# A change to a kernel

A Trainium2 kernel in raw Bass. Each change is traced through the code before it is run; then its result is given, and at the end why.

## The inputs

From the reference program:

~~~python
D_MODEL = 2048
BATCH = 1
SEQ = 256
DEPTH = 1
DEC_BATCH = 1
DEC_SEQ = 256
PAST_LEN = 128
RET_HEADS = 8
RET_DK = 128
RET_DV = 128
RET_QK = RET_HEADS * RET_DK
RET_WIDTH = RET_HEADS * RET_DV
CHUNK = 128
DIFF_HEADS = 8
DIFF_DQK = 64
DIFF_DV = 128
DIFF_QK = DIFF_HEADS * 2 * DIFF_DQK
DIFF_WIDTH = DIFF_HEADS * DIFF_DV
Q_BLOCK = 128
MIX_WIDTH = RET_WIDTH + DIFF_WIDTH
P_IN = 2 * RET_QK + 2 * RET_WIDTH + 2 * DIFF_QK + DIFF_WIDTH
PEER_HEADS = 8
PEER_NKEYS = 128
PEER_N = PEER_NKEYS * PEER_NKEYS
PEER_QDIM = 256
PEER_TOPK = 16
TOKEN_BLOCK = 128
EPS = 1e-6
kernel_name = "hybrid_retention_diffattn_peer_encoder"
_drawn_inputs = setup_inputs
def setup_inputs(seed: int = 0) -> dict:
    key = jax.random.key(seed)
    ks = jax.random.split(key, 32)
    f32 = jnp.float32
    nrm = lambda k, shape, s: jax.random.normal(k, shape, f32) * s
    base_logit = jnp.log(2.0 ** (5.0 + jnp.arange(RET_HEADS, dtype=f32)) - 1.0)
    return {
        "x_prompt": nrm(ks[0], (BATCH, SEQ, D_MODEL), 1.0),
        "x_sample": nrm(ks[1], (DEC_BATCH, DEC_SEQ, D_MODEL), 1.0),
        "c_prompt": nrm(ks[2], (BATCH, D_MODEL), 1.0),
        "c_sample": nrm(ks[3], (DEC_BATCH, D_MODEL), 1.0),
        "ada_w": nrm(ks[4], (DEPTH, D_MODEL, 6 * D_MODEL), 0.5 * D_MODEL ** -0.5),
        "ada_b": nrm(ks[5], (DEPTH, 6 * D_MODEL), 0.02),
        "mix_pre_w": 1.0 + nrm(ks[6], (DEPTH, D_MODEL), 0.02),
        "mix_post_w": 1.0 + nrm(ks[7], (DEPTH, D_MODEL), 0.02),
        "ffn_pre_w": 1.0 + nrm(ks[8], (DEPTH, D_MODEL), 0.02),
        "ffn_post_w": 1.0 + nrm(ks[9], (DEPTH, D_MODEL), 0.02),
        "w_in": nrm(ks[10], (DEPTH, D_MODEL, P_IN), D_MODEL ** -0.5),
        "w_out": nrm(ks[11], (DEPTH, MIX_WIDTH, D_MODEL), MIX_WIDTH ** -0.5),
        "ret_decay_fwd": base_logit[None] + nrm(ks[12], (DEPTH, RET_HEADS), 0.1),
        "ret_decay_bwd": base_logit[None] + nrm(ks[13], (DEPTH, RET_HEADS), 0.1),
        "ret_gn_w": 1.0 + nrm(ks[14], (DEPTH, RET_WIDTH), 0.02),
        "diff_lambda_q1": nrm(ks[15], (DEPTH, DIFF_DQK), 0.1),
        "diff_lambda_k1": nrm(ks[16], (DEPTH, DIFF_DQK), 0.1),
        "diff_lambda_q2": nrm(ks[17], (DEPTH, DIFF_DQK), 0.1),
        "diff_lambda_k2": nrm(ks[18], (DEPTH, DIFF_DQK), 0.1),
        "diff_subln_w": 1.0 + nrm(ks[19], (DEPTH, DIFF_DV), 0.02),
        "peer_w_query": nrm(ks[20], (DEPTH, D_MODEL, PEER_HEADS * PEER_QDIM), D_MODEL ** -0.5),
        "peer_sub_keys": nrm(ks[21], (DEPTH, PEER_HEADS, 2, PEER_NKEYS, PEER_QDIM // 2), (PEER_QDIM // 2) ** -0.5),
        "peer_u": nrm(ks[22], (DEPTH, PEER_N, D_MODEL), D_MODEL ** -0.5),
        "peer_v": nrm(ks[23], (DEPTH, PEER_N, D_MODEL), D_MODEL ** -0.5),
    }
def setup_inputs(seed=0):
    import zlib
    import numpy as np
    out = dict(_drawn_inputs(seed))
    spreads = {}
    factors = {'ffn_post_w': 8.0, 'ret_gn_w': 2.908}
    for name, (base, spread) in spreads.items():
        noise = np.random.default_rng([zlib.crc32(name.encode()), seed]).standard_normal(out[name].shape)
        drawn = base * np.exp(spread * noise) if base else spread * noise
        out[name] = __import__('jax').numpy.asarray(drawn.astype(out[name].dtype))
    for name, factor in factors.items():
        out[name] = (out[name] * factor).astype(out[name].dtype)
    return out
~~~

## The kernel

This version passes the check below. Parts that the changes do not touch are left out, as marked.

~~~python
import math
import numpy as np
P = 128
D = 2048
KD = D // P
SEQ = 256
GROUPS = 2
TPG = SEQ // P
NT = GROUPS * TPG
T = NT * P
HEADS = 8
DQK = 64
MODS = 6
NB = 512
ADA_BLOCKS = 2 * D // NB
LATE = 3 * KD
HEAD_COLS = LATE // 8
# ... lines 18 to 23 stand in the diff
LAM_INIT = 0.8 - 0.6 * math.exp(-0.3 * 0)
PEER_HEADS = 8
NKEYS = 128
TOPK = 16
SLOTS = PEER_HEADS * TOPK
WOC = 256
# ... lines 30 to 34 left out
ND = T - P - XT
# ... lines 36 to 40 left out
RAW = 3
# ... lines 42 to 74 left out
def build_program(nc, x, ct, c_rows, ada_w, ada_wt, ada_b, rows, w_t, w_v, w_o, w_q, keys_t, decay, lams, post1, pre2, post2,
# ... lines 76 to 80 left out
    ALU, ACT, AX = mybir.AluOpType, mybir.ActivationFunctionType, mybir.AxisListType.X
    ds = bass.ds
    with ExitStack() as ctx:
# ... lines 84 to 88 left out
        sizes = [NT * D, NT * D, NT * D, 14336]
        arena = sbuf("arena", [P, sum(sizes)])
        X0, H0, M0, W0 = (sum(sizes[:n]) for n in range(4))
        big_x, big_h, big_m, big_w = (arena[:, a:a + n] for a, n in zip((X0, H0, M0, W0), sizes))
        small = sbuf("small", [P, 11264])
        def placed(name, at, shape, dtype=f32):
            return nc.alloc_sbuf_tensor_at("sb_" + name, shape, dtype, offset=base + 4 * at)
        def rounded(name, at, shape):
            return placed(name, at, shape, f32r)
        ret_out = sbuf("ret_out", [P, 8 * P])
        tops = sbuf("tops", [P, PIECE])
# ... lines 100 to 105 stand in the diff
        w_raw = placed("w_raw", W0, [P, 2, WT])
        w_high = rounded("w_high", W0 + 2 * WT, [P, 2, WT])
        w_low = rounded("w_low", W0 + 4 * WT, [P, 2, WT])
        mix_out_sb = big_w[:, 6 * WT:6 * WT + 2 * T].rearrange("p (w t) -> p w t", w=2)
        o_sb = big_h[:, :].rearrange("p (t d) -> p t d", t=NT)
        mix_t = big_m[:, :].rearrange("p (k t) -> p k t", k=KD)
        def carver(arena):
            at = [0]
            def take(n):
                at[0] += n
                assert at[0] <= arena.shape[1], at[0]
                return arena[:, at[0] - n:at[0]]
            return take
        take = carver(small)
# ... lines 120 to 122 left out
        gate = take(NT * P).rearrange("p (t c) -> p t c", t=NT)
# ... lines 124 to 137 left out
        silu_r, silu_re = (small[0:GROUPS * KD, a:a + P] for a in (4096, 4096 + P))
        silu_b = big_x[:, 0:GROUPS * D].rearrange("p (g d) -> p g d", g=GROUPS)
        col_ring = big_x[:, GROUPS * D:GROUPS * D + 4 * PIECE].rearrange("p (r d) -> p r d", r=4)
# ... lines 141 to 148 stand in the diff
        raw_ring = placed("raw_ring", X0 + LOOP, [P, RAW, D])
        raw_lo = rounded("raw_lo", X0 + LOOP, [P, RAW, D])
        h2a = o_sb[:, 0, :]
# ... lines 152 to 165 left out
        take = carver(placed("route_a", at, [P, D // 2]))
# ... lines 167 to 172 left out
        take = carver(placed("kept", at, [P, 512]))
        eidx_a = take(SLOTS).bitcast(u32)
        gates_a = take(SLOTS)
        eidx_x = take(XSLOTS).bitcast(u32)
# ... lines 177 to 183 stand in the diff
        w_hi = rounded("w_hi", at, [P, S8 + 2, ND])
        w_lo = rounded("w_lo", at + (S8 + 2) * ND, [P, S8 + 2, ND])
        early_w = placed("early_w", at + (S8 + 2) * ND, [P, S8 + 2, ND])
        stage = [placed(f"stage{n}", a, [P, NKEYS, STAGE]) for n, a in enumerate((at, M0))]
        take = carver(placed("route_b", at, [P, 7 * D // 2]))
# ... lines 189 to 214 left out
        take = carver(tiny)
        ss_x = take(8)
        rstd_x = take(8)
        nt_a, nt_b, nt_y = take(8), take(8), take(8)
# ... lines 219 to 225 left out
        bn6 = take(NT * 6).rearrange("p (t s) -> p t s", t=NT)
        mv = take(NT * 2).rearrange("p (t s) -> p t s", t=NT)
# ... lines 228 to 233 stand in the diff
        dif_ss = take(4)
        sub_w = take(1)
        late_all = take(SLOTS)
        mod_cols = late_all[:, 0:GROUPS * LATE].rearrange("p (g c) -> p g c", g=GROUPS)
# ... lines 238 to 240 left out
        take = carver(ret_out)
# ... lines 242 to 248 stand in the diff
        def bank(i):
            return psum[:, i * NB:(i + 1) * NB]
        names = """consts rows_in x_in cols_in sumsq silu_e silu colsT cols_ev a1_cols lg_e lam_e lg_rdy
            silu_rows silu_out silu_in col_in0 col_in1 col_in2 col_in3 col_a col_used late_cols late_t late_row late_out bias_in silu_w gate2_cols gate2_t gate2_bias gate2_row gate2_out
# ... lines 253 to 259 stand in the diff
            gr_in0 gr_in1 gr_in2 gr_used hid_gelu hid_w fin_in last_in pick_x yt_done sq_done zs y y_out
            dve pool spare""".split()
        S = {n: semaphore("s_" + n) for n in names}
        block = ctx.enter_context(nc.Block())
        def wait(eng, name, value):
            if not isinstance(value, int) or value > 0:
                eng.wait_ge(S[name], value)
        def wait_alone(eng, name, value):
            wait(eng, name, value)
            eng.sem_inc(S["spare"], 1)
        PRE1, GN, SUB = 4 * KD, 5 * KD, 5 * KD + HEADS
# ... lines 271 to 274 left out
        def _(sp):
            sp.dma_start(silu_c, ct).then_inc(S["consts"], 16)
            sp.dma_start(silu_r, c_rows).then_inc(S["consts"], 16)
            sp.dma_start(ident[:, :], ident_c).then_inc(S["consts"], 16)
            sp.dma_start(iota[:, :], iota_c).then_inc(S["consts"], 16)
            sp.dma_start(lg_all, decay.partition_broadcast(P)).then_inc(S["rows_in"], 16)
            sp.dma_start(lam_in, lams.partition_broadcast(P)).then_inc(S["rows_in"], 16)
            sp.dma_start(cols_in[MOD_ROWS:MOD_ROWS + KD + HEADS + 1, :], rows).then_inc(S["cols_in"], 16)
            def ada_load(n, r):
                sp.dma_start(ada_ring[r], ada_w[ds(n, 1)].rearrange("a p k n -> p (a k) n")).then_inc(S[f"ada_in{r}"], 16)
                sp.dma_start(bias_rows[:, r, :], ada_b[:, ds(n * NB, NB)].partition_broadcast(GROUPS)).then_inc(S[f"ada_in{r}"], 16)
# ... lines 286 to 313 left out
            def col_load(h, n):
                if not (isinstance(h, int) and h == 0 and n < 4):
                    wait(sp, "col_used", h * PIECES + n - 3)
                sp.dma_start(col_ring[:, n % 4, :], ada_wt[ds(h * HEAD_COLS + n // 2, 1), :, n % 2, :].rearrange("a p k -> p (a k)"))\
                    .then_inc(S[f"col_in{n % 4}"], 16)
            def mix_store(a):
                sp.wait_ge(S["out_te"], 2 * a + 2)
                for w in range(2):
                    sp.dma_start(mix_d[w, ds(a, 1)].rearrange("a p t -> p (a t)"), mix_out_sb[:, w, :]).then_inc(S["mix_out"], 16)
            def head_loads(h, first=False, second=False, last=False):
                for n in range(8):
                    if n == 0 and not first:
                        wait(sp, "dif_sd", 4 * (h - 1))
                        sp.dma_start(alibi, alibi_c[ds(h - 1, 1)].rearrange("a p t k -> p (a t) k")).then_inc(S["alibi_in"], 16)
# ... lines 328 to 337 left out
                piece_load(0, n)
# ... lines 339 to 344 stand in the diff
            sp.wait_ge(S["silu_in"], 32)
            head_loads(0, first=True)
            head_loads(1, second=True)
            with sp.Fori(2, HEADS - 1) as h:
                head_loads(h)
# ... lines 350 to 411 stand in the diff
            def unit_load(k):
# ... lines 413 to 433 stand in the diff
            for n in range(6, 2 * PEER_HEADS):
                sp.wait_ge(S["q_mm"], n - 3)
                query_load(n)
# ... lines 437 to 502 left out
        def _(pe):
# ... lines 504 to 529 left out
            def split_products(b, parts, start, stop):
                (a_hi, a_lo), (b_hi, b_lo) = parts
                mm(b, a_hi, b_hi, start=start, stop=False)
                mm(b, a_hi, b_lo, start=False, stop=False)
                return mm(b, a_lo, b_hi, start=False, stop=stop)
# ... lines 535 to 558 left out
                    pe.sem_inc(S["proj"], 1)
            def ret_scores(a, g):
                wait(pe, "proj_ev", 8 * a + 2)
                wait(pe, "out_te", 2 * (a - 1) + g + 1)
                for s in range(TPG):
                    last = mm(bank(4 + g)[:, s * SEQ:(s + 1) * SEQ], k_t[:, (g * TPG + s) * P:(g * TPG + s + 1) * P],
                              q_t[:, g * SEQ:(g + 1) * SEQ], start=True, stop=True)
                last.then_inc(S["ret_s"], 1)
# ... lines 567 to 596 left out
            def dif_values(a, u):
# ... lines 598 to 607 left out
            def out_transposes(a, w):
# ... lines 609 to 617 left out
            def head_step(h, a):
# ... lines 619 to 643 left out
            head_step(0, None)
# ... lines 645 to 683 stand in the diff
                if n < 2:
# ... lines 685 to 692 left out
            def key_scores(hd):
                for m in range(2):
                    wait(pe, "q_ev", 2 * hd + m + 1)
                    wait(pe, "sc_dve", 2 * (hd - 2) + m + 1)
                    for t in range(NT):
# ... lines 698 to 704 stand in the diff
                if hd:
# ... lines 706 to 712 left out
            def up_product(k, b, i, place, r):
# ... lines 714 to 717 left out
                if i < 2 * KD:
                    kk, part = i // 2, h2_lo if i % 2 else h2_hi
# ... lines 720 to 725 left out
                kk = i - 2 * KD
# ... lines 727 to 807 left out
        def _(act):
# ... lines 809 to 831 left out
            def decay_exp(a):
                act.wait_ge(S["dlog"], a + 1)
                wait(act, "ret_pd", 2 * a)
                acti(decay_tab, decay_log, ACT.Exp).then_inc(S["dtab"], 1)
# ... lines 836 to 853 left out
            def soft_exp(a, u):
                wait(act, "dif_m", 4 * a + u // TPG * TPG + 2)
                for m in range(2):
                    last = acti(soft[:, u, m, :], soft[:, u, m, :], ACT.Exp, bias=nmax[:, u, m:m + 1],
                                accum_out=esum[:, u, m:m + 1])
                last.then_inc(S["dif_e"], 1)
            def attn_evacuate(a, u):
                wait(act, "dif_t", 4 * a + u + 1)
                wait(act, "dif_v", 4 * (a - 1) + u + 1)
                acti(attn_t[:, u, :, :], bank(4 + u % 2)[:, 0:SEQ].rearrange("p (s q) -> p s q", s=TPG), ACT.Copy)\
                    .then_inc(S["dif_te"], 1)
            def dif_square(a, u):
                wait(act, "dif_v", 4 * a + u + 1)
                acti(soft[:, u, 0, 0:P], bank(6 + u % 2)[:, 0:P], ACT.Square, accum_out=dif_ss[:, u:u + 1])\
                    .then_inc(S["dif_sq"], 1)
            def out_evacuate(a, w):
# ... lines 870 to 872 left out
                scale = sub_w if w else cols[:, ds(GN + a, 1)]
                acti(mix_out_sb[:, w, :], bank(4 + w), ACT.Copy, scale=scale).then_inc(S["out_te"], 1)
            def head_step(h, a, last=False):
# ... lines 876 to 914 left out
            head_step(0, None)
            head_step(1, 0)
# ... lines 917 to 968 stand in the diff
                acti(qt_sb[:, m, :], bank(m), ACT.Copy).then_inc(S["q_ev"], 1)
            def unit_high(k):
                wait(act, f"un_in{k % RAW}", 16 * (k // RAW + 1))
                wait(act, "un_half", k - 1)
                wait(act, "un_lo", k - 1)
                acti(raw_hi[:, k % 2, :], raw_ring[:, k % RAW, :], ACT.Copy).then_inc(S["un_hi"], 1)
            def up_gelu(k, b):
# ... lines 976 to 978 left out
                acti(kept(b) if b < EARLY else gelu_sb[:, b % 2, :], bank(b % 2)[:, 0:ND], ACT.Gelu).then_inc(S["gelu"], 1)
            def w_high_part(b):
                wait(act, "gated", b + 1)
                acti(w_hi[:, slot_of(b), :], kept(b) if b < EARLY else gelu_sb[:, b % 2, :], ACT.Copy).then_inc(S["w_hi"], 1)
# ... lines 983 to 1044 left out
        def _(dve):
            vec = nc.vector
            chain = [0]
            def link(ins):
                chain[0] += 1
                ins.then_inc(S["dve"], 1)
                dve.wait_ge(S["dve"], chain[0])
# ... lines 1052 to 1060 left out
            def rsqrt(link, out_, v, y, a):
                link(vec.tensor_scalar(a.bitcast(i32), v.bitcast(i32), 1, None, ALU.logical_shift_right))
                link(vec.tensor_scalar(y.bitcast(i32), a.bitcast(i32), -1.0, float(RSQRT_MAGIC), ALU.mult, ALU.add))
                for n in range(3):
                    link(vec.scalar_tensor_tensor(a, y, -0.5, y, ALU.mult, ALU.mult))
                    link(vec.scalar_tensor_tensor(a, a, 1.0, v, ALU.mult, ALU.mult))
                    link(vec.scalar_tensor_tensor(out_ if n == 2 else y, a, 1.5, y, ALU.add, ALU.mult))
# ... lines 1068 to 1141 left out
            def ret_decay(a, g, link):
                wait(dve, "ret_s", 2 * a + g + 1)
                wait(dve, "dtab", a + 1)
                wait(dve, "ret_v", 2 * (a - 1) + g + 1)
                for s in range(TPG):
                    last = vec.tensor_tensor(ret_p[:, g, s, :], bank(4 + g)[:, s * SEQ:(s + 1) * SEQ],
                                             decay_tab[:, P * (1 - s):P * (1 - s) + SEQ], ALU.mult)
                last.then_inc(S["ret_pd"], 1)
# ... lines 1150 to 1159 left out
            def dif_combine(a, u, link):
                wait(dve, "dif_e", 4 * a + u + 1)
                wait(dve, "dif_t", 4 * (a - 1) + u + 1)
                link(vec.reciprocal(coef[:, u, :], esum[:, u, :]))
                vec.tensor_scalar(coef[:, u, 1:2], coef[:, u, 1:2], lam[:, 0:1], None, ALU.mult)
                link(vec.tensor_scalar(attn[:, u, :], soft[:, u, 0, :], coef[:, u, 0:1], None, ALU.mult))
                vec.scalar_tensor_tensor(attn[:, u, :], soft[:, u, 1, :], coef[:, u, 1:2], attn[:, u, :], ALU.mult, ALU.add)\
                    .then_inc(S["dif_c"], 1)
# ... lines 1168 to 1196 left out
                vec.tensor_tensor(gate[:, t, :], e_g[:, t, :], bank(t)[:, P:2 * P], ALU.mult).then_inc(S["gate"], 1)
            def late_piece(n, w, silu, place, part, used):
# ... lines 1199 to 1204 left out
                vec.tensor_tensor_reduce(out=w, in0=w, in1=silu[1], scale=1.0, scalar=0.0, op0=ALU.mult, op1=ALU.add,
                                         accum_out=mod_part[:, half, 1, c:c + 1]).then_inc(S["col_used"], 1)
            def late_pieces(h, pieces):
                for n in pieces:
                    half, place = n % 2, n % 4
# ... lines 1210 to 1215 left out
            def head_step(h, a, link):
# ... lines 1217 to 1246 left out
            def plain(ins, alone=False):
# ... lines 1248 to 1252 left out
            with dve.Fori(2, HEADS) as h:
                c = Chain(chain[0] - 2 * PER_HEAD, h, PER_HEAD)
                head_step(h, h - 1, c)
# ... lines 1256 to 1311 stand in the diff
                link(last)
# ... lines 1313 to 1468 left out
            for t in range(NT):
# ... lines 1470 to 1474 left out
                wait(dve, "y", t - RAW + 1)
                vec.tensor_tensor(z, y, gate2_sb[t // TPG], ALU.mult).then_inc(S["zs"], 1)
# ... lines 1477 to 1479 left out
                vec.scalar_tensor_tensor(last_x[t], z, nt_y[:, 4 + t:5 + t], last_x[t], ALU.mult, ALU.add).then_inc(S["y"], 1)
        @block.gpsimd
        def _(pool):
            with pool.Fori(0, HEADS) as h:
                for n in range(8):
                    wait(pool, "w_high", 8 * h + n + 1)
# ... lines 1486 to 1496 stand in the diff
                ins.then_inc(S["pool"], 1)
                pool.wait_ge(S["pool"], steps[0])
# ... lines 1499 to 1573 left out
    mod_d = nc.dram_tensor("mod_scratch", (GROUPS, MODS * D), mybir.dt.float32).ap()
    silu_d = nc.dram_tensor("silu_scratch", (GROUPS, D), mybir.dt.float32).ap()
    mix_d = nc.dram_tensor("mix_scratch", (2, HEADS, P, T), mybir.dt.float32).ap()
    g_d = nc.dram_tensor("table_scratch", (NSTAGE, P, NKEYS * STAGE), mybir.dt.float32).ap()
    x1_d = nc.dram_tensor("x1_scratch", (T, D), mybir.dt.float32).ap()
# ... lines 1579 to 1581 left out
~~~

## The check

Each version is built for the chip and then run in the instruction-level simulator with its race detector on. The run must end, and the outputs must be finite and agree with the reference within bounds. A version can fail by a data race, a semaphore race, a deadlock, NaN or inf, wrong values, a read of memory that it has not written, or a refusal by the build. The simulator fills memory that was never written with NaN and refuses most reads of bytes that still belong to an earlier tile.

## Change 1, to the kernel above

~~~diff
--- before.py
+++ after.py
@@ -18,6 +18,7 @@
 PIECE = D // 2
 PIECES = 2 * HEAD_COLS
 LAST_PIECES = 2 * KD
+PER_BLOCK = 5
 WT = KD * P
 WV = KD // 4 * 3 * P
 EPS = 1e-6
@@ -100,6 +101,7 @@
         ident = sbuf("ident", [P, P])
         cols = sbuf("cols", [P, 96])
         tiny = sbuf("tiny", [P, 512])
+        SM = sum(sizes)
         x_sb = big_x[:, :].rearrange("p (t d) -> p t d", t=NT)
         h_hi = rounded("h_hi", H0, [P, KD, T])
         h_lo = rounded("h_lo", M0, [P, KD, T])
@@ -141,8 +143,17 @@
         ada_ring = [a.rearrange("p (k n) -> p k n", k=KD) for a in ada_ring]
         mix_hi = rounded("mix_hi", X0, [P, KD, T])
         mix_lo = rounded("mix_lo", M0, [P, KD, T])
-        post1_sb, pre2_sb = (small[:, i * D:(i + 1) * D] for i in (1, 2))
-        coefs = [[big_w[:, i * D:(i + 1) * D] for i in (4, 5, 6)], [small[:, 3 * D:4 * D], small[:, 4 * D:5 * D], big_w[:, 0:D]]]
+        post1_sb = small[:, 2 * D:3 * D]
+        gate1_sb = [small[:, (4 - g) * D:(5 - g) * D] for g in range(GROUPS)]
+        x_t = [placed(f"x_t{t}", SM + a, [P, D])[:, :] for t, a in enumerate((0, D, 2 * D, 5 * D))]
+        pre2_row, scale2_row0, shift2_row0, scale2_row1 = (big_x[:, n * D:(n + 1) * D] for n in (1, 2, 3, 0))
+        shift2_row1 = big_w[:, 0:D]
+        scale2_rows, shift2_rows = (scale2_row0, scale2_row1), (shift2_row0, shift2_row1)
+        take = carver(big_w[:, 6 * WT + 2 * T:6 * WT + 4 * T])
+        mod_bias, mod_late = take(P)[0:GROUPS * LATE, :], take(P)[0:GROUPS * LATE, :]
+        rows2 = take(P)[0:3 * KD, :]
+        diag = take(2 * P).rearrange("p (r c) -> p r c", r=2)
+        junk_o = mix_out_sb.rearrange("p w t -> p (w t)").rearrange("p (r c) -> p r c", c=WOC)
         h2_t = placed("h2_t", M0, [P, KD, T])
         LOOP = D
         h2x = placed("h2x", X0, [P, D])[:, :]
@@ -177,7 +188,6 @@
         gates_x = take(XSLOTS)
         hid_all = take(DOTS)
         pick_x = take(XT)
-        SM = sum(sizes)
         at = SM + D
         raw_hi = rounded("raw_hi", at, [P, 2, D])
         at += 2 * D
@@ -228,6 +238,8 @@
         nmax = take(4 * 2).rearrange("p (u m) -> p u m", u=4)
         esum = take(4 * 2).rearrange("p (u m) -> p u m", u=4)
         coef = take(4 * 2).rearrange("p (u m) -> p u m", u=4)
+        shift2_cols, scale2_cols = (cols[:, n * 2 * KD:(n + 1) * 2 * KD].rearrange("p (g k) -> p g k", g=GROUPS) for n in range(2))
+        ss_part = cols[:, 4 * KD:4 * KD + 4 * 8].rearrange("p (t b) -> p t b", t=NT)
         iota = sbuf("iota", [P, NKEYS])
         iota16 = iota[:, 0:TOPK]
         ss_out = take(4)
@@ -242,7 +254,6 @@
         ret_o = take(NT * P).rearrange("p (t c) -> p t c", t=NT)
         diff_o = take(NT * P).rearrange("p (t c) -> p t c", t=NT)
         products = tops[:, :]
-        mod_bias, mod_late = tops[0:GROUPS * LATE, 0:P], tops[0:GROUPS * LATE, P:2 * P]
         silu_w = [placed(f"silu_w{g}", a, [P, D])[:, :] for g, a in enumerate((SM, SM + 5 * D))]
         col_ring_w = placed("col_ring_w", SM + D, [P, 2, PIECE])
         psum = ctx.enter_context(nc.psum_tensor("ps_all", [P, 8 * NB], f32))
@@ -253,7 +264,7 @@
             ada_in0 ada_in1 ada_mm ada_row mod_out0 mod_out1 xs xtr h_tmp h_high h_low
             w_in0 w_in1 w_high w_low mix_out mix_in alibi_in proj proj_v proj_ev gate
             dlog dtab ret_s ret_pd ret_v ret_n dif_s dif_sd dif_m dif_e dif_c dif_t dif_te dif_v dif_sq dif_n out_t out_te
-            mix_hi mix_lo wo_half wo_mm wo_act wo_dve coef_in gate1_in shift2_in coef o_sq x1 x1_sq h2 h2tr h2tr_ev
+            mix_hi mix_lo mix_lo_p mod2 wo_half wo_mm wo_ev coef_in coef o_sq x2_in x1 x1_sq diag row_in h2 h2tr h2tr_ev h2tr_dv
             wq_a wq_b wq_in0 wq_in1 wq_in2 wq_in3 key_in q_mm q_ev sc_mm sc_dve route dec gl_in gl_exp
             h2_hi h2_lo g_fin bs_t bs_ev g_hot g_mm g_ev g_out0 g_out1 g_quarter0 g_quarter1 g_quarter2 g_quarter3
             x1_out h2x_in xe_in un_in0 un_in1 un_in2 un_hi un_lo un_half un_done g_in0 g_in1 gelu gated w_hi w_lo y_ev
@@ -339,6 +350,11 @@
             sp.wait_ge(S["cols_ev"], 1)
             sp.wait_ge(S["lg_rdy"], 1)
             sp.dma_start(dist, dist_c).then_inc(S["rows_in"], 16)
+            for g in range(GROUPS):
+                sp.dma_start(mod_bias[g * LATE:(g + 1) * LATE, :], ada_b[0, 2 * D:5 * D].rearrange("(c p) -> c p", p=P))\
+                    .then_inc(S["bias_in"], 16)
+            sp.dma_start(rows2[0:2 * KD, :], ada_b[0, 3 * D:5 * D].rearrange("(c p) -> c p", p=P)).then_inc(S["bias_in"], 16)
+            sp.dma_start(rows2[2 * KD:3 * KD, :], pre2[0].rearrange("(c p) -> c p", p=P)).then_inc(S["bias_in"], 16)
             sp.wait_ge(S["xtr"], KD)
             for g in range(GROUPS):
                 sp.dma_start(silu_b[:, g, :], silu_d[g:g + 1, :].partition_broadcast(P)).then_inc(S["silu_in"], 16)
@@ -350,62 +366,56 @@
             head_loads(HEADS - 1, last=True)
             sp.wait_ge(S["dif_sd"], 4 * (HEADS - 1))
             sp.dma_start(alibi, alibi_c[HEADS - 1]).then_inc(S["alibi_in"], 16)
-            mix_store(HEADS - 2)
             def wo_load(b, half):
                 wait(sp, "w_low", 8 * HEADS + 2 * b + half - 1)
                 sp.dma_start(w_raw[:, half, :], w_o[ds(b, 1), half].rearrange("a p k n -> p (a k n)")).then_inc(S[f"w_in{half}"], 16)
             for half in range(2):
                 wo_load(0, half)
+            mix_store(HEADS - 2)
             sp.wait_ge(S["proj"], 8 * HEADS)
-            def coef_load(g, n):
-                v = (2, 4, 3)[n]
-                return sp.dma_start(coefs[g][n], mod_d[g:g + 1, v * D:(v + 1) * D].partition_broadcast(P))
-            def mix_load(heads):
-                sp.wait_ge(S["mix_out"], 32 * heads.stop)
-                for w in range(2):
-                    sp.dma_start(mix_t[:, w * HEADS + heads.start:w * HEADS + heads.stop, :], mix_d[w, heads].rearrange("a p t -> p a t"))\
-                        .then_inc(S["mix_in"], 16)
-            mix_load(slice(0, HEADS - 1))
-            sp.wait_ge(S["col_used"], HEADS * PIECES)
-            for g in range(GROUPS):
-                sp.dma_start(mod_bias[g * LATE:(g + 1) * LATE, :], ada_b[0, 2 * D:5 * D].rearrange("(c p) -> c p", p=P))\
-                    .then_inc(S["bias_in"], 16)
-            mix_store(HEADS - 1)
-            mix_load(slice(HEADS - 1, HEADS))
+            sp.wait_ge(S["mix_out"], 32 * (HEADS - 1))
+            for w in range(2):
+                sp.dma_start(mix_t[:, w * HEADS:(w + 1) * HEADS - 1, :], mix_d[w, 0:HEADS - 1].rearrange("a p t -> p a t"))\
+                    .then_inc(S["mix_in"], 16)
             sp.wait_ge(S["late_row"], 1)
             for g in range(GROUPS):
                 sp.dma_start(mod_d[g, 2 * D:5 * D].rearrange("(c p) -> c p", p=P), mod_late[g * LATE:(g + 1) * LATE, :])\
                     .then_inc(S["late_out"], 16)
-            sp.wait_ge(S["late_out"], 32)
+            sp.wait_ge(S["late_out"], 16 * GROUPS)
+            def mod_row(dst, g, v, name):
+                sp.dma_start(dst, mod_d[g:g + 1, v * D:(v + 1) * D].partition_broadcast(P)).then_inc(S[name], 16)
             sp.wait_ge(S["out_te"], 2 * HEADS)
+            sp.dma_start(post1_sb, post1.partition_broadcast(P)).then_inc(S["coef_in"], 16)
+            for g in range(GROUPS):
+                mod_row(gate1_sb[g], g, 2, "coef_in")
             for g in range(GROUPS):
                 sp.dma_start(silu_w[g], silu_d[g:g + 1, :].partition_broadcast(P)).then_inc(S["silu_w"], 16)
             def last_col_load(n):
                 wait(sp, "col_used", HEADS * PIECES + n - 1)
                 sp.dma_start(col_ring_w[:, n % 2, :], ada_wt[LATE + n // 2, :, n % 2, :]).then_inc(S[f"col_in{n % 2}"], 16)
-            for n in range(2):
-                last_col_load(n)
-            sp.dma_start(pre2_sb, pre2.partition_broadcast(P)).then_inc(S["coef_in"], 16)
-            for g, n in ((1, 0), (1, 1), (0, 2)):
-                coef_load(g, n).then_inc(S["coef_in"], 16)
+            begun = 0
             for n in range(2, 2 * (D // WOC)):
                 wo_load(n // 2, n % 2)
-                for c in range(2 * n - 2, 2 * n if n < 2 * (D // WOC) - 1 else LAST_PIECES):
+                upto = min(PER_BLOCK * (n - 1) // 2 + 1, LAST_PIECES)
+                for c in range(begun, upto):
                     last_col_load(c)
+                begun = upto
             sp.wait_ge(S["col_used"], HEADS * PIECES + LAST_PIECES)
-            sp.dma_start(post1_sb, post1.partition_broadcast(P)).then_inc(S["coef_in"], 16)
+            sp.wait_ge(S["coef"], GROUPS)
+            for t in range(NT):
+                sp.dma_start(x_t[t], x[t * P:(t + 1) * P, :]).then_inc(S["x2_in"], 16)
             sp.wait_ge(S["wo_mm"], D // WOC * NT)
-            for n in range(2):
-                coef_load(0, n).then_inc(S["gate1_in"], 16)
-            for t in range(NT):
-                sp.dma_start(x_sb[:, t, :], x[t * P:(t + 1) * P, :]).then_inc(S["x_in"], 16)
-            coef_load(1, 2).then_inc(S["shift2_in"], 16)
             sp.dma_start(wq_first[0][:, :, :], w_q[0, 0]).then_inc(S["wq_a"], 16)
+            sp.wait_ge(S["x1_sq"], 1)
             sp.dma_start(keys_sb, keys_t).then_inc(S["key_in"], 16)
             sp.dma_start(wq_first[1][:, :, :], w_q[0, 1]).then_inc(S["wq_b"], 16)
             for t in range(NT):
                 sp.wait_ge(S["x1"], t + 1)
-                sp.dma_start(x1_d[t * P:(t + 1) * P, :], x_sb[:, t, :]).then_inc(S["x1_out"], 16)
+                sp.dma_start(x1_d[t * P:(t + 1) * P, :], o_sb[:, t, :]).then_inc(S["x1_out"], 16)
+            sp.dma_start(pre2_row, pre2.partition_broadcast(P)).then_inc(S["row_in"], 16)
+            for g in range(GROUPS):
+                mod_row(scale2_rows[g], g, 4, "row_in")
+                mod_row(shift2_rows[g], g, 3, "row_in")
             def query_load(n):
                 w = n - 2
                 sp.dma_start(wq_ring[w % 4][:, :, :], w_q[n // 2, n % 2]).then_inc(S[f"wq_in{w % 4}"], 16)
@@ -413,21 +423,18 @@
                 kind, n = ORDER[k]
                 rows_ = u_t[n] if kind == "up" else v_t[n // VG, n % VG]
                 sp.dma_start(raw_ring[:, k % RAW, :], rows_).then_inc(S[f"un_in{k % RAW}"], 16)
-            sp.wait_ge(S["h2tr"], 8)
+            sp.wait_ge(S["x1_out"], 16 * NT)
+            sp.wait_ge(S["h2tr"], 12)
             query_load(2)
-            sp.wait_ge(S["h2"], NT)
-            sp.wait_ge(S["x1_sq"], NT)
-            sp.wait_ge(S["x1_out"], 16 * NT)
+            query_load(3)
+            sp.wait_ge(S["h2"], 2)
             for a in range(XG):
                 sp.dma_start(h2x[a * XT:(a + 1) * XT, :], o_sb[P - XT:P, NT - 1, :]).then_inc(S["h2x_in"], 16)
             query_load(4)
-            sp.wait_ge(S["h2tr"], 12)
-            query_load(3)
-            sp.wait_ge(S["h2tr"], 16)
+            for k in range(RAW):
+                unit_load(k)
             sp.wait_ge(S["h2x_in"], 16 * XG)
             query_load(5)
-            for k in range(RAW):
-                unit_load(k)
             for g in range(GROUPS):
                 sp.dma_start(gate2_bias[g * KD:(g + 1) * KD, :], ada_b[0, 5 * D:MODS * D].rearrange("(c p) -> c p", p=P))\
                     .then_inc(S["gate2_bias"], 16)
@@ -645,39 +652,76 @@
             head_step(1, 0)
             with pe.Fori(2, HEADS) as h:
                 head_step(h, h - 1)
-            head_step(None, HEADS - 1)
+            def wo_part(t, r, half, kks):
+                for kk in kks:
+                    k, c, toks = half * KD // 2 + kk, slice(kk * WOC, (kk + 1) * WOC), slice(t * P, (t + 1) * P)
+                    last = split_products(bank(4 * r + t)[:, 0:WOC], ((mix_hi[:, k, toks], mix_lo[:, k, toks]),
+                                                                      (w_high[:, half, c], w_low[:, half, c])), k == 0, k == KD - 1)
+                return last
             def wo_block(b, r):
                 for half in range(2):
                     wait(pe, "w_low", 8 * HEADS + 2 * b + half + 1)
                     for t in range(NT):
-                        for kk in range(KD // 2):
-                            k, c, toks = half * KD // 2 + kk, slice(kk * WOC, (kk + 1) * WOC), slice(t * P, (t + 1) * P)
-                            last = split_products(bank(4 * r + t)[:, 0:WOC], ((mix_hi[:, k, toks], mix_lo[:, k, toks]),
-                                                                              (w_high[:, half, c], w_low[:, half, c])),
-                                                  k == 0, k == KD - 1)
+                        last = wo_part(t, r, half, range(KD // 2))
                         if half:
                             last.then_inc(S["wo_mm"], 1)
                     if not half:
                         last.then_inc(S["wo_half"], 1)
-            pe.wait_ge(S["out_te"], 2 * HEADS)
+            a, early = HEADS - 1, range(KD // 2 - 1)
+            for g in range(GROUPS):
+                ret_scores(a, g)
+            for u in range(2):
+                dif_scores(a, u)
+            pe.wait_ge(S["gate"], NT * HEADS)
             pe.wait_ge(S["late_cols"], 1)
-            nc.tensor.transpose(bank(7)[0:GROUPS * LATE, 0:P], late_all[:, 0:GROUPS * LATE], ident[:, :]).then_inc(S["late_t"], 1)
-            pe.wait_ge(S["mix_lo"], 4)
-            wo_block(0, 0)
-            pe.wait_ge(S["late_row"], 1)
+            pe.wait_ge(S["bias_in"], 64)
+            nc.tensor.transpose(bank(0)[0:GROUPS * LATE, 0:P], late_all[:, 0:GROUPS * LATE], ident[:, :]).then_inc(S["late_t"], 1)
+            nc.tensor.transpose(bank(1)[:, 0:3 * KD], rows2, ident[0:3 * KD, 0:3 * KD]).then_inc(S["late_t"], 1)
+            for u in range(2, 4):
+                dif_scores(a, u)
+            for g in range(GROUPS):
+                ret_values(a, g)
+            for u in range(2):
+                dif_transposes(a, u)
+            for u in range(2):
+                dif_values(a, u)
+            for u in range(2, 4):
+                dif_transposes(a, u)
+            for u in range(2, 4):
+                dif_values(a, u)
+            out_transposes(a, 0)
+            pe.wait_ge(S["mod2"], 1)
+            pe.wait_ge(S["w_low"], 8 * HEADS + 1)
+            pe.wait_ge(S["mix_lo"], 1)
+            for t in range(NT):
+                wo_part(t, 0, 0, early)
+            out_transposes(a, 1)
+            pe.wait_ge(S["w_low"], 8 * HEADS + 2)
+            pe.wait_ge(S["mix_lo_p"], 1)
+            for t in range(NT):
+                wo_part(t, 0, 1, early)
+            pe.wait_ge(S["mix_lo"], 3)
+            for t in range(NT):
+                last = wo_part(t, 0, 0, (KD // 2 - 1,))
+            last.then_inc(S["wo_half"], 1)
+            for t in range(NT):
+                wo_part(t, 0, 1, (KD // 2 - 1,)).then_inc(S["wo_mm"], 1)
             wo_block(1, 1)
             with pe.Fori(1, D // WOC // 2) as i:
                 for r in range(2):
-                    wait(pe, "wo_dve" if r else "wo_act", NT * i)
+                    wait(pe, "wo_ev", NT * (2 * i + r - 1))
                     wo_block(2 * i + r, r)
-            pe.wait_ge(S["wo_act"], NT * D // WOC // 2)
             for t in range(NT):
-                pe.wait_ge(S["h2"], t + 1)
+                pe.wait_ge(S["diag"], t + 1)
+                if t < 2:
+                    pe.wait_ge(S["wo_ev"], D // WOC * NT)
+                else:
+                    pe.wait_ge(S["h2tr_ev"], 4 * (t - 1))
                 for kk in range(4):
-                    wait(pe, "h2tr_ev", 4 * (t - 1) + kk + 1)
                     for j in range(4):
                         k = 4 * kk + j
-                        last = nc.tensor.transpose(bank(kk)[:, j * P:(j + 1) * P], o_sb[:, t, k * P:(k + 1) * P], ident[:, :])
+                        last = mm(bank(4 * (t % 2) + kk)[:, j * P:(j + 1) * P], o_sb[:, t, k * P:(k + 1) * P], diag[:, t % 2, :],
+                                  start=True, stop=True)
                     last.then_inc(S["h2tr"], 1)
             def query(hd, m):
                 n = 2 * hd + m
@@ -698,7 +742,8 @@
                         last = mm(bank(2 + m + 4 * (hd % 2))[:, t * P:(t + 1) * P], qt_sb[:, m, t * P:(t + 1) * P],
                                   keys_sb[:, (2 * hd + m) * NKEYS:(2 * hd + m + 1) * NKEYS], start=True, stop=True)
                     last.then_inc(S["sc_mm"], 1)
-            pe.wait_ge(S["h2tr_ev"], 4 * NT)
+            pe.wait_ge(S["h2tr_ev"], 12)
+            pe.wait_ge(S["h2tr_dv"], 4)
             pe.wait_ge(S["key_in"], 16)
             for hd in range(PEER_HEADS):
                 query(hd, 0)
@@ -917,52 +962,69 @@
             with act.Fori(2, HEADS - 1) as h:
                 head_step(h, h - 1)
             head_step(HEADS - 1, HEADS - 2, last=True)
-            head_step(None, HEADS - 1)
-            for n, heads in enumerate((slice(0, HEADS - 1), slice(HEADS - 1, HEADS))):
-                act.wait_ge(S["mix_in"], 32 * (n + 1))
-                act.wait_ge(S["late_t"], 1)
-                for w in range(2):
-                    ks = slice(w * HEADS + heads.start, w * HEADS + heads.stop)
-                    acti(mix_hi[:, ks, :], mix_t[:, ks, :], ACT.Copy).then_inc(S["mix_hi"], 1)
             def wo_high(b, half):
                 wait(act, f"w_in{half}", 16 * (4 * HEADS + b + 1))
-                if not (isinstance(b, int) and b == 0):
+                if b:
                     wait(act, "wo_mm" if half else "wo_half", NT * b if half else b)
                 acti(w_high[:, half, :], w_raw[:, half, :], ACT.Copy).then_inc(S["w_high"], 1)
-            def wo_turn(i, last=False):
-                wo_high(2 * i + 1, 0)
+            def mix_high(w):
+                act.wait_ge(S["mix_in"], 32)
+                act.wait_ge(S["col_used"], HEADS * PIECES)
+                ks = slice(w * HEADS, (w + 1) * HEADS - 1)
+                acti(mix_hi[:, ks, :], mix_t[:, ks, :], ACT.Copy).then_inc(S["mix_hi"], 1)
+            a = HEADS - 1
+            decay_exp(a)
+            act.wait_ge(S["proj"], 8 * HEADS)
+            wo_high(0, 0)
+            for u in range(2):
+                soft_exp(a, u)
+            wo_high(0, 1)
+            for u in range(2, 4):
+                soft_exp(a, u)
+            for u in range(2):
+                attn_evacuate(a, u)
+            mix_high(0)
+            for u in range(2):
+                dif_square(a, u)
+            for u in range(2, 4):
+                attn_evacuate(a, u)
+            mix_high(1)
+            for u in range(2, 4):
+                dif_square(a, u)
+            for w in range(2):
+                k = w * HEADS + a
+                act.wait_ge(S["out_t"], 2 * a + w + 1)
+                acti(mix_t[:, k, :], bank(4 + w), ACT.Copy, scale=sub_w if w else cols[:, GN + a:GN + a + 1]).then_inc(S["out_te"], 1)
+                act.wait_ge(S["out_te"], 2 * a + w + 1)
+                acti(mix_hi[:, k, :], mix_t[:, k, :], ACT.Copy).then_inc(S["mix_hi"], 1)
+            for b in range(D // WOC):
+                if b + 1 < D // WOC:
+                    wo_high(b + 1, 0)
                 for t in range(NT):
-                    wait_alone(act, "wo_mm", (2 * i) * NT + t + 1)
-                    acti(o_sb[:, t, ds(2 * i * WOC, WOC)], bank(t)[:, 0:WOC], ACT.Copy).then_inc(S["wo_act"], 1)
-                wo_high(2 * i + 1, 1)
-                if not last:
-                    for half in range(2):
-                        wo_high(2 * i + 2, half)
-            act.wait_ge(S["proj"], 8 * HEADS)
-            for half in range(2):
-                wo_high(0, half)
-            with act.Fori(0, D // WOC // 2 - 1) as i:
-                wo_turn(i)
-            wo_turn(D // WOC // 2 - 1, last=True)
-            act.wait_ge(S["wo_dve"], NT * D // WOC // 2)
-            act.wait_ge(S["wo_act"], NT * D // WOC // 2)
-            junk = psum[:, 4 * NB:8 * NB]
-            for t in range(NT):
-                wait(act, "o_sq", t)
-                acti(junk, o_sb[:, t, :], ACT.Square, accum_out=ss_x[:, t:t + 1]).then_inc(S["o_sq"], 1)
-            def h2_evacuate(t):
-                for kk in range(4):
+                    act.wait_ge(S["wo_mm"], b * NT + t + 1)
+                    wait(act, "o_sq", b * NT + t - 3)
+                    acti(junk_o[:, t, :], bank(4 * (b % 2) + t)[:, 0:WOC], ACT.Square, accum_out=ss_part[:, t, b:b + 1]).then_inc(S["o_sq"], 1)
+                if b + 1 < D // WOC:
+                    wo_high(b + 1, 1)
+            def x1_square(t):
+                act.wait_ge(S["x1"], t + 1)
+                acti(x_t[t], o_sb[:, t, :], ACT.Square, accum_out=ss_x[:, 4 + t:5 + t]).then_inc(S["x1_sq"], 1)
+            def h2_evacuate(t, kks):
+                for kk in kks:
                     act.wait_ge(S["h2tr"], 4 * t + kk + 1)
-                    acti(h2_t[:, 4 * kk:4 * kk + 4, t * P:(t + 1) * P], bank(kk).rearrange("p (j c) -> p j c", j=4), ACT.Copy)\
-                        .then_inc(S["h2tr_ev"], 1)
-            act.wait_ge(S["o_sq"], NT)
-            for t in range(NT):
-                act.wait_ge(S["x1"], t + 1)
-                wait(act, "x1_sq", t)
-                acti(junk, x_sb[:, t, :], ACT.Square, accum_out=ss_x[:, 4 + t:5 + t]).then_inc(S["x1_sq"], 1)
-                if t >= 1:
-                    h2_evacuate(t - 1)
-            h2_evacuate(NT - 1)
+                    for j in range(4):
+                        k = 4 * kk + j
+                        last = acti(h2_t[:, k, t * P:(t + 1) * P], bank(4 * (t % 2) + kk)[:, j * P:(j + 1) * P], ACT.Identity,
+                                    scale=scale2_cols[:, t // TPG, k:k + 1], bias=shift2_cols[:, t // TPG, k:k + 1])
+                    last.then_inc(S["h2tr_ev"], 1)
+            for t in range(3):
+                x1_square(t)
+            h2_evacuate(0, range(2))
+            x1_square(3)
+            h2_evacuate(0, range(2, 4))
+            h2_evacuate(1, range(4))
+            for t in range(2, NT):
+                h2_evacuate(t, range(2))
             def query_evacuate(hd, m):
                 wait(act, "q_mm", 2 * hd + m + 1)
                 wait(act, "sc_mm", 2 * (hd - 1) + m + 1)
@@ -1256,56 +1318,101 @@
                 c.done()
             chain[0] += (HEADS - 2) * PER_HEAD
             dve.sem_inc(S["late_cols"], 1)
-            head_step(None, HEADS - 1, plain)
-            dve.wait_ge(S["late_t"], 1)
-            dve.wait_ge(S["bias_in"], 32)
-            vec.tensor_tensor(mod_late, bank(7)[0:GROUPS * LATE, 0:P], mod_bias, ALU.add).then_inc(S["late_row"], 1)
-            for n, heads in enumerate((slice(0, HEADS - 1), slice(HEADS - 1, HEADS))):
-                for w in range(2):
-                    ks = slice(w * HEADS + heads.start, w * HEADS + heads.stop)
-                    dve.wait_ge(S["mix_hi"], 2 * n + w + 1)
-                    vec.tensor_tensor(mix_lo[:, ks, :], mix_t[:, ks, :], mix_hi[:, ks, :].bitcast(f32), ALU.subtract)\
-                        .then_inc(S["mix_lo"], 1)
-            def coef_products(g):
-                vec.tensor_tensor(coefs[g][0], coefs[g][0], post1_sb, ALU.mult).then_inc(S["coef"], 1)
-                vec.scalar_tensor_tensor(coefs[g][1], coefs[g][1], 1.0, pre2_sb, ALU.add, ALU.mult).then_inc(S["coef"], 1)
+            a = HEADS - 1
+            for g in range(GROUPS):
+                ret_decay(a, g, plain)
+            for u in range(2):
+                dif_soft(a, u, plain)
+            dve.wait_ge(S["late_t"], 2)
+            dve.wait_ge(S["bias_in"], 64)
+            vec.tensor_tensor(mod_late, bank(0)[0:GROUPS * LATE, 0:P], mod_bias, ALU.add).then_inc(S["late_row"], 1)
+            shift2_b, scale2_b, pre2_b = (bank(1)[:, n * KD:(n + 1) * KD].unsqueeze(1).to_broadcast([P, GROUPS, KD]) for n in range(3))
+            vec.tensor_tensor(shift2_cols, mod_cols[:, :, KD:2 * KD], shift2_b, ALU.add)
+            link(vec.tensor_tensor(scale2_cols, mod_cols[:, :, 2 * KD:3 * KD], scale2_b, ALU.add))
+            vec.scalar_tensor_tensor(scale2_cols, scale2_cols, 1.0, pre2_b, ALU.add, ALU.mult).then_inc(S["mod2"], 1)
+            for u in range(2, 4):
+                dif_soft(a, u, plain)
+            for u in range(2):
+                dif_combine(a, u, plain)
+            ret_norm(a, plain)
+            for u in range(2, 4):
+                dif_combine(a, u, plain)
+            def mix_low(ks, n):
+                dve.wait_ge(S["mix_hi"], n)
+                vec.tensor_tensor(mix_lo[:, ks, :], mix_t[:, ks, :], mix_hi[:, ks, :].bitcast(f32), ALU.subtract)\
+                    .then_inc(S["mix_lo"], 1)
+            mix_low(slice(0, HEADS - 1), 1)
+            for pair in range(2):
+                dif_norm(a, pair, plain)
+            for w in range(2):
+                mix_low(slice(w * HEADS + a, w * HEADS + a + 1), 3 + w)
+            dve.wait_ge(S["late_row"], 1)
+            dve.wait_ge(S["coef_in"], 16 * (1 + GROUPS))
+            for g in range(GROUPS):
+                vec.tensor_tensor(gate1_sb[g], gate1_sb[g], post1_sb, ALU.mult).then_inc(S["coef"], 1)
             dve.wait_ge(S["silu_w"], 16 * GROUPS)
-            dve.wait_ge(S["late_out"], 16 * GROUPS)
-            for i in range(D // WOC // 2):
-                for n in range(i * LAST_PIECES // 4, (i + 1) * LAST_PIECES // 4):
+            dve.wait_ge(S["coef"], GROUPS)
+            def wo_evacuate(b, t):
+                wait(dve, "o_sq", b * NT + t + 1)
+                vec.tensor_tensor(o_sb[:, t, b * WOC:(b + 1) * WOC], bank(4 * (b % 2) + t)[:, 0:WOC],
+                                  gate1_sb[t // TPG][:, b * WOC:(b + 1) * WOC], ALU.mult).then_inc(S["wo_ev"], 1)
+            LAST = D // WOC - 1
+            for b in range(LAST + 1):
+                for n in range(b * PER_BLOCK, min((b + 1) * PER_BLOCK, LAST_PIECES)):
                     half = n % 2
                     late_piece(n, col_ring_w[:, half, :], [silu_w[g][:, half * PIECE:(half + 1) * PIECE] for g in range(GROUPS)],
                                half, 16 * (HEADS * PIECES // 4 + n // 2 + 1), HEADS * PIECES + n)
-                for t in range(NT):
-                    wait(dve, "wo_mm", (2 * i + 1) * NT + t + 1)
-                    vec.tensor_copy(o_sb[:, t, (2 * i + 1) * WOC:(2 * i + 2) * WOC], bank(4 + t)[:, 0:WOC]).then_inc(S["wo_dve"], 1)
+                if b < LAST:
+                    for t in range(NT):
+                        wo_evacuate(b, t)
+            def root(tiles, out_):
+                link(vec.tensor_scalar(nt_a[:, 0:2], ss_x[:, tiles], 1.0 / D, EPS, ALU.mult, ALU.add))
+                rsqrt(link, out_, nt_a[:, 0:2], nt_y[:, 0:2], nt_b[:, 0:2])
+            def o_root(first):
+                tiles = slice(first, first + 2)
+                dve.wait_ge(S["o_sq"], LAST * NT + first + 2)
+                link(vec.tensor_reduce(ss_x[:, tiles], ss_part[:, tiles, :], axis=AX, op=ALU.add))
+                root(tiles, rstd_x[:, tiles])
+            def residual(t):
+                dve.wait_ge(S["wo_ev"], LAST * NT + t + 1)
+                dve.wait_ge(S["x2_in"], 16)
+                vec.scalar_tensor_tensor(o_sb[:, t, :], o_sb[:, t, :], rstd_x[:, t:t + 1], x_t[t], ALU.mult, ALU.add).then_inc(S["x1"], 1)
+            def x1_root(first):
+                dve.wait_ge(S["x1_sq"], first + 2)
+                root(slice(4 + first, 6 + first), rstd_x[:, 4 + first:6 + first])
+                for t in range(first, first + 2):
+                    wait(dve, "h2tr", 4 * (t - 1))
+                    vec.tensor_scalar(diag[:, t % 2, :], ident[:, :], rstd_x[:, 4 + t:5 + t], None, ALU.mult).then_inc(S["diag"], 1)
+            wo_evacuate(LAST, 0)
+            wo_evacuate(LAST, 1)
+            o_root(0)
+            residual(0)
+            residual(1)
+            wo_evacuate(LAST, 2)
+            wo_evacuate(LAST, 3)
+            o_root(2)
+            residual(2)
+            x1_root(0)
+            residual(3)
+            x1_root(2)
+            for t in range(2, NT):
+                for kk in range(2, 4):
+                    dve.wait_ge(S["h2tr"], 4 * t + kk + 1)
+                    for j in range(4):
+                        k = 4 * kk + j
+                        last = vec.tensor_scalar(h2_t[:, k, t * P:(t + 1) * P], bank(4 * (t % 2) + kk)[:, j * P:(j + 1) * P],
+                                                 scale2_cols[:, t // TPG, k:k + 1], shift2_cols[:, t // TPG, k:k + 1], ALU.mult, ALU.add)
+                    last.then_inc(S["h2tr_dv"], 1)
             dve.wait_ge(S["col_used"], HEADS * PIECES + LAST_PIECES)
             vec.tensor_tensor(gate2_cols, mod_part[:, 0], mod_part[:, 1], ALU.add).then_inc(S["gate2_cols"], 1)
-            dve.wait_ge(S["coef_in"], 16 * 5)
-            coef_products(1)
-            dve.wait_ge(S["gate1_in"], 32)
-            coef_products(0)
-            dve.wait_ge(S["o_sq"], NT)
-            link(vec.tensor_scalar(nt_a[:, 0:NT], ss_x[:, 0:NT], 1.0 / D, EPS, ALU.mult, ALU.add))
-            rsqrt(link, rstd_x[:, 0:NT], nt_a[:, 0:NT], nt_y[:, 0:NT], nt_b[:, 0:NT])
-            for g in range(GROUPS):
-                gate1_sb, scale2_sb, shift2_sb = coefs[g]
-                dve.wait_ge(S["coef"], 2 * GROUPS)
-                if g:
-                    dve.wait_ge(S["shift2_in"], 16)
-                for tt in range(TPG):
-                    t = g * TPG + tt
-                    link(vec.scalar_tensor_tensor(o_sb[:, t, :], o_sb[:, t, :], rstd_x[:, t:t + 1], gate1_sb, ALU.mult, ALU.mult))
-                    dve.wait_ge(S["x_in"], 16 * 2 * NT)
-                    vec.tensor_tensor(x_sb[:, t, :], x_sb[:, t, :], o_sb[:, t, :], ALU.add).then_inc(S["x1"], 1)
-                tiles = slice(4 + g * TPG, 4 + (g + 1) * TPG)
-                dve.wait_ge(S["x1_sq"], (g + 1) * TPG)
-                link(vec.tensor_scalar(nt_a[:, 0:TPG], ss_x[:, tiles], 1.0 / D, EPS, ALU.mult, ALU.add))
-                rsqrt(link, rstd_x[:, tiles], nt_a[:, 0:TPG], nt_y[:, 0:TPG], nt_b[:, 0:TPG])
-                for tt in range(TPG):
-                    t = g * TPG + tt
-                    link(vec.scalar_tensor_tensor(o_sb[:, t, :], x_sb[:, t, :], rstd_x[:, 4 + t:5 + t], scale2_sb, ALU.mult, ALU.mult))
-                    vec.tensor_tensor(o_sb[:, t, :], o_sb[:, t, :], shift2_sb, ALU.add).then_inc(S["h2"], 1)
+            dve.wait_ge(S["row_in"], 16 * (1 + 2 * GROUPS))
+            dve.wait_ge(S["x1_out"], 16 * NT)
+            dve.wait_ge(S["h2tr"], 4 * NT)
+            dve.wait_ge(S["x1"], NT)
+            for g, t in enumerate((0, NT - 1)):
+                link(vec.scalar_tensor_tensor(scale2_rows[g], scale2_rows[g], 1.0, pre2_row, ALU.add, ALU.mult))
+                link(vec.scalar_tensor_tensor(o_sb[:, t, :], o_sb[:, t, :], rstd_x[:, 4 + t:5 + t], scale2_rows[g], ALU.mult, ALU.mult))
+                vec.tensor_tensor(o_sb[:, t, :], o_sb[:, t, :], shift2_rows[g], ALU.add).then_inc(S["h2"], 1)
             def top16(values, work, best, where, link):
                 for t in range(NT):
                     last = vec.max(best[:, t, 0:8], values(t))
@@ -1486,11 +1593,16 @@
                     w = WT if n < 4 else WV
                     nc.gpsimd.tensor_tensor(w_low[:, n % 2, 0:w], w_raw[:, n % 2, 0:w], w_high[:, n % 2, 0:w].bitcast(f32), ALU.subtract)\
                         .then_inc(S["w_low"], 1)
-            with pool.Fori(0, D // WOC) as b:
+            for b in range(D // WOC):
                 for half in range(2):
                     wait(pool, "w_high", 8 * HEADS + 2 * b + half + 1)
                     nc.gpsimd.tensor_tensor(w_low[:, half, :], w_raw[:, half, :], w_high[:, half, :].bitcast(f32), ALU.subtract)\
                         .then_inc(S["w_low"], 1)
+                if b == 0:
+                    pool.wait_ge(S["mix_hi"], 2)
+                    ks = slice(HEADS, 2 * HEADS - 1)
+                    nc.gpsimd.tensor_tensor(mix_lo[:, ks, :], mix_t[:, ks, :], mix_hi[:, ks, :].bitcast(f32), ALU.subtract)\
+                        .then_inc(S["mix_lo_p"], 1)
             steps = [0]
             def link(ins):
                 steps[0] += 1
~~~

### Trace

1. Hunks in order.
 - PER_BLOCK = 5 is added, and SM moves up.
 - `coefs` goes: `post1_sb` and `gate1_sb` take rows in `small`, the second-norm rows go to `big_x` and, for `shift2_row1`, to `big_w`, and the `x_t` tiles are placed from the start of `small`. `mod_bias`, `mod_late`, `rows2` and `diag` go into the tail of `big_w`. `junk_o` goes over `mix_out_sb`.
 - `shift2_cols`, `scale2_cols` and `ss_part` go over `cols`.
 - The names gain `mix_lo_p mod2 wo_ev x2_in diag row_in h2tr_dv`.
 - SP loads biases early, mix heads 0..6 once, gate1, the `x_t` tiles, then second-norm rows late.
 - PE unrolls head 7, splits output block 0 and transposes through `diag`.
 - ACT squares from PSUM. DVE evacuates with the gate, then runs residual, roots and `diag`.
 - Pool unrolls its output loop and computes one `mix_lo` slice.

2. Placement in floats per partition. D = 2048 and `small` holds 11264. `x_t` starts at 0, 2048, 4096 and 10240. The last ends at 12288, which is 1024 past `small`, and `ret_out` (8*P = 1024) is the next allocation printed. `silu_w[1]` already used that same span, `SM + 5 * D`. `post1_sb` 4096..6144, `gate1_sb` 6144..10240 and `col_ring_w` 2048..4096 are disjoint. The `big_w` tail is 14336 - 13312 = 1024, and the carver takes 128+128+128+256 = 640, so it fits. Whether unseen lines also use that tail is not printed.

3. `cols` reuse. GN = 80, so `ss_part` (64..95) covers the GN columns. ACT's last reader is `scale=... cols[:, GN + a:GN + a + 1]`, followed by `act.wait_ge(S["out_te"], 2 * a + w + 1)`, and the first `accum_out=ss_part` comes later on ACT. `sub_w` lives in `tiny`. That overlap is ordered.

4. Late columns. `bias_in` gets four increments of 16, and PE and DVE both wait for 64. PE transposes into banks 0 and 1 after `gate` 32. DVE reads one PSUM input per instruction: `mod_cols` with `shift2_b`, then `scale2_cols` with `pre2_b`. The scale add is linked before its reuse. PE waits for `mod2` before `wo_part` writes banks 0..3. The other readers of banks 0..3 stand in left-out lines, as do the makers of `dlog`, so nothing is claimed on those.

5. Mix parts. `mix_hi` counts 1 (k 0..6), 2 (k 8..14), 3 (k 7) and 4 (k 15), all on ACT. DVE's `mix_low` calls wait for 1, 3 and 4 and give `mix_lo` 1, 2, 3. Pool waits for 2 and gives `mix_lo_p` 1. PE waits for `mix_lo` 1, then `mix_lo_p` 1, then `mix_lo` 3 before k = 7 and 15. `start` holds only at k = 0 and `stop` only at k = 15, which is issued last. Each tile has its own bank, so no zero region of another group is cleared. `mix_high` waits for `col_used` 96, so `silu_b` and the column ring under X0 are finished with.

6. Output blocks. PE block b = 2i + r waits for `wo_ev` 4(b - 1): 4 for b = 2, 16 for b = 5, 24 for b = 7. That is block b - 2 evacuated. DVE reads a bank only after `wait(dve, "o_sq", b * NT + t + 1)`, so ACT has left that bank, and the Trainium skill's PSUM page makes bank × quadrant the unit to keep apart. `junk_o[:, t]` is rewritten only after `o_sq` b*4 + t - 3.

7. Does the column ring deadlock against the weight loads? At n = 2 `upto` is 3, so pieces 0..2 load, and piece 2 waits for `col_used` 97. At n = 4, piece 7 waits for piece 5, which belongs to DVE block 1 and needs block 0 evacuated; that uses weight loads 0 to 2. At n = 14 `upto` is 32, and piece 31 waits for piece 29 in DVE block 5, which needs block 4 evacuated, weight loads up to 10. Conversely DVE block b needs piece 5b + 4, loaded by n = 2b + 3; the weight load before it waits for `w_low` 64 + 2b + 2, and its own load for `col_used` 96 + 5b + 3, that is for piece 5b + 2 of the same block. No cycle appears.

8. The `x_t` tiles, write side. SP waits for `col_used` 128 and `coef` 2, which release `silu_w`, `col_ring_w` and `post1_sb`. It then issues four loads: `sp.dma_start(x_t[t], x[t * P:(t + 1) * P, :]).then_inc(S["x2_in"], 16)`. The total is 64. The overwrites are safe.

9. The `x_t` tiles, read side. `residual(t)` waits for `wo_ev` 28 + t + 1 and `dve.wait_ge(S["x2_in"], 16)`, then reads `x_t[t]`. The threshold is 16 for every t, although tile t arrives by the (t+1)th DMA. For t = 0 it is met by the first load at best. For t = 1 it is already met while the second DMA may still be writing `x_t[1]`, and the same holds for t = 2 and 3.

10. Does anything else carry the later loads to DVE before `residual(1)`? SP never waits for `x2_in`. After the loads it waits for `wo_mm` and issues `wq_first[0]`, and an issue does not imply an earlier DMA's completion. DVE's waits between are `o_sq`, `wo_ev` and its own chain. `o_sq` comes from ACT, which waits for nothing fed by `x2_in`; `x1_square` itself waits for `x1`. So the write of `x_t[1]` by DMA and its read by DVE are unordered. The skill's DMA page says one semaphore shared by DMAs in flight does not tell which data has landed.

11. Is it a semaphore race first? The removed code waited for `mix_in` 32 while a second `mix_load` on the same SP queue could already be adding to `mix_in`, and that version passes. So the check seems to let increments of one queue's DMAs count in order. Under that reading the wait of 16 names the first load, and what remains is the unprotected read of `x_t[1]`: a data race. If the increments are not taken as ordered, the same wait would be reported as a semaphore race.

12. Remaining places. `h2_t` evacuation waits for `h2tr`. PE reuses a bank set only after `h2tr_ev` 4(t - 1). For t = 3 that is 8, which covers the ACT evacuation of t = 1. `diag[:, t % 2]` is rewritten after `h2tr` 4(t - 1). DVE's tail rewrites `o_sb` tiles 0 and 3 after `x1_out` 64, `h2tr` 16 and full `row_in` 80. Only tiles 0 and 3 need h2 rows, by `h2a` and the h2x loads. These close on the printed waits.

13. Weighing. The one printed fault is `dve.wait_ge(S["x2_in"], 16)` guarding four tiles. It holds on every schedule as a missing order, whatever the arrival times, so a detector should report it at `x_t[1]`. NaN would not be expected, since those bytes held earlier data. Hidden lines (`dlog`, bank readers) leave smaller risks. The forecast is a data race, with a semaphore race as the runner-up.

Verdict before the run: it fails with a data race (chance of passing: 7 in 100).

### Result

The version failed with a semaphore race.

~~~text
SemaphoreRace: DVE (I-15005) waits for semaphore $183 s_x2_in >= 16, which can be met by SP (I-635) (incremented it to 16) and also by SP (I-638) (incremented it to 64): on hardware the wait may pass after either.
~~~

## Trying a fix

Steps 9 to 11 found it: DVE's `s_x2_in >= 16` can be met by SP's I-635 (to 16) or I-638 (to 64), the first and likely last of four `x_t` loads in flight. The repair must count all four: 16 * NT.

~~~diff
--- before.py
+++ after.py
@@ -1376,5 +1376,5 @@
             def residual(t):
                 dve.wait_ge(S["wo_ev"], LAST * NT + t + 1)
-                dve.wait_ge(S["x2_in"], 16)
+                dve.wait_ge(S["x2_in"], 16 * NT)
                 vec.scalar_tensor_tensor(o_sb[:, t, :], o_sb[:, t, :], rstd_x[:, t:t + 1], x_t[t], ALU.mult, ALU.add).then_inc(S["x1"], 1)
             def x1_root(first):
~~~

The wait now needs 64, the whole total of `x2_in`, so no uncounted increment is left and every `x_t` tile has landed before `residual` reads it. The loads wait only for `col_used` 128 and `coef` 2, both raised by DVE before `residual(0)`, so no deadlock appears. The other printed DMA totals, 32, 48, 64 and 80, match. What remains is a second fault after this point, such as an overlap of `wq_first` or `keys_sb`, whose places are left out. Chance of passing: 84 in 100.

The patched version passed the check.

The pass confirms that the shared wait of 16 was the fault; it was not run on a chip. The patch cures it and keeps the change. It gives up an overlap: `residual(0)` now waits for the last `x_t` load too. "The loads wait only for `col_used` 128 and `coef` 2" is too narrow: in program order SP also passes `wait(sp, "w_low", ...)` in `wo_load` first. Its doubt about `wq_first` and `keys_sb` guessed at left-out lines.

## Why change 1 failed

An increment that a wait did not count is safe when it is ordered after the wait, or after the increments that the wait counted. The later `x_t` loads are ordered after neither.

The Trainium skill's DMA page gives the reason: up to 16 engines finish a DMA's share independently, and two DMAs in flight can fill one wait together. Four early increments from each of the four loads already make 16 with no tile whole, so `x_t[0]` is unprotected as well as tiles 1 to 3.

Before the change, the residual's read of x waited for `16 * 2 * NT` on `x_in`.

A chip would be exposed too: the page reports stale partitions measured on trn2 for such a shared semaphore. Slack before `residual(0)` might hide it.

The trace in hindsight. Steps 9 and 10 reached the lines and the page's rule. Step 11 then set the rule aside: "So the check seems to let increments of one queue's DMAs count in order." That was inferred only from the removed `mix_in` wait of 32 having passed. Why that wait was not reported is not settled by what is printed. The DMA page denies FIFO completion per issuing engine, so that order does not hold on a chip, and the message shows that the check does not assume it for these loads either. The semaphore race belonged first. Step 13 carried the error on: the detector reported the wait on `s_x2_in`, not the read of `x_t[1]`.

Step 9's "For t = 0 it is met by the first load at best" is also wrong: later loads can supply part of the 16. The printed loop of four `then_inc(S["x2_in"], 16)` with no wait between, set against a threshold of 16, showed both before the run.

Step 10's missing order between the load of `x_t[1]` and its read is real, but it follows from the same wait. The patched version does not have it.

To carry over. When several DMAs are issued onto one semaphore with no wait between them, compare each wait for their data with the count the semaphore reaches when all of them have landed: a threshold below that count identifies no single DMA, not even the first.
